# A change to a kernel

A Trainium2 kernel in Tile. Each change is traced through the code before it is run; then its result is given, and at the end why.

## The reference

~~~python
import math
import jax, jax.numpy as jnp
from jax import lax
import numpy as np
D_MODEL = 1024
BATCH = 1
SEQ = 512
DEPTH = 2
EXPAND = 2
BRANCH = EXPAND * D_MODEL
N_HEADS = 16
QK_HALF = 64
V_DIM = 2 * QK_HALF
QK_WIDTH = N_HEADS * 2 * QK_HALF
N_MIXERS = 2
CHUNK = 128
SGU_GROUPS = 16
SGU_GROUP_DIM = BRANCH // SGU_GROUPS
N_BUCKETS = 32
MAX_DISTANCE = 128
Q_BLOCK = 128
EPS = 1e-6
N_ATTN = (DEPTH + 1) // 2
N_SGU = DEPTH // 2
kernel_name = "hybrid_diffattn_chunked_sgu"
def rms_norm(x, g):
    xf = x.astype(jnp.float32)
    y = xf * lax.rsqrt(jnp.mean(xf * xf, axis=-1, keepdims=True) + EPS)
    return (y * g.astype(jnp.float32)).astype(x.dtype)
def t5_bucket(rel):
    n = jnp.maximum(-rel, 0)
    max_exact = N_BUCKETS // 2
    nf = jnp.maximum(n, 1).astype(jnp.float32)
    large = max_exact + (jnp.log(nf / max_exact) / math.log(MAX_DISTANCE / max_exact)
                         * (N_BUCKETS - max_exact)).astype(jnp.int32)
    large = jnp.minimum(large, N_BUCKETS - 1)
    return jnp.where(n < max_exact, n, large)
def diff_attention_branch(h, w_in, lq1, lk1, lq2, lk2, subln_g, rel_bias, lam_init):
    B, S, _ = h.shape
    proj = h @ w_in
    q = proj[..., :QK_WIDTH].reshape(B, S, N_HEADS, 2, QK_HALF)
    k = proj[..., QK_WIDTH:2 * QK_WIDTH].reshape(B, S, N_HEADS, 2, QK_HALF)
    v = proj[..., 2 * QK_WIDTH:2 * QK_WIDTH + BRANCH].reshape(B, S, N_HEADS, V_DIM)
    gate = proj[..., 2 * QK_WIDTH + BRANCH:]
    lam = (jnp.exp(jnp.sum(lq1.astype(jnp.float32) * lk1.astype(jnp.float32)))
           - jnp.exp(jnp.sum(lq2.astype(jnp.float32) * lk2.astype(jnp.float32))) + lam_init)
    q = q.transpose(3, 0, 2, 1, 4)
    k = k.transpose(3, 0, 2, 1, 4)
    v = v.transpose(0, 2, 1, 3)
    k1, k2 = k[0], k[1]
    nb = S // Q_BLOCK
    qb = q.reshape(2, B, N_HEADS, nb, Q_BLOCK, QK_HALF).transpose(3, 0, 1, 2, 4, 5)
    k_pos = jnp.arange(S, dtype=jnp.int32)
    scale = QK_HALF ** -0.5
    table = rel_bias.astype(jnp.float32)
    def block(args):
        i, q_i = args
        q_pos = i * Q_BLOCK + jnp.arange(Q_BLOCK, dtype=jnp.int32)
        rel = k_pos[None, :] - q_pos[:, None]
        bias = table[t5_bucket(rel)].transpose(2, 0, 1)
        causal = rel <= 0
        def probs(qq, kk):
            s = jnp.einsum('bhqd,bhkd->bhqk', qq, kk).astype(jnp.float32) * scale + bias
            s = jnp.where(causal, s, -jnp.inf)
            return jax.nn.softmax(s, axis=-1)
        a = probs(q_i[0], k1) - lam * probs(q_i[1], k2)
        return jnp.einsum('bhqk,bhkd->bhqd', a.astype(v.dtype), v)
    o = lax.map(block, (jnp.arange(nb, dtype=jnp.int32), qb))
    o = o.transpose(1, 0, 3, 2, 4).reshape(B, S, N_HEADS, V_DIM)
    o = rms_norm(o, subln_g) * (1.0 - lam_init)
    o = o.reshape(B, S, BRANCH)
    return o * jax.nn.silu(gate)
def spatial_gating_branch(h, w_in, v_gain, w_s, b_s):
    B, S, _ = h.shape
    proj = h @ w_in
    u = proj[..., :BRANCH]
    v = rms_norm(proj[..., BRANCH:2 * BRANCH], v_gain)
    gate = proj[..., 2 * BRANCH:]
    v = v.reshape(B, S // CHUNK, CHUNK, SGU_GROUPS, SGU_GROUP_DIM)
    causal = jnp.tril(jnp.ones((CHUNK, CHUNK), dtype=bool))
    w = jnp.where(causal[None], w_s, jnp.zeros((), w_s.dtype))
    y = jnp.einsum('gts,bcsgd->bctgd', w, v) + b_s.T[:, :, None]
    y = y.reshape(B, S, BRANCH)
    return u * y * jax.nn.silu(gate)
def setup_inputs(seed: int = 0) -> dict:
    key = jax.random.key(seed)
    ks = jax.random.split(key, 17)
    f32 = jnp.float32
    n = lambda k, shape, s: jax.random.normal(k, shape, f32) * s
    return {
        "x": n(ks[0], (BATCH, SEQ, D_MODEL), 1.0),
        "rel_bias": n(ks[1], (N_BUCKETS, N_HEADS), 0.5),
        "attn_norm": 1.0 + n(ks[2], (N_ATTN, D_MODEL), 0.02),
        "attn_w_in": n(ks[3], (N_ATTN, D_MODEL, 2 * QK_WIDTH + 2 * BRANCH), D_MODEL ** -0.5),
        "attn_lam_q1": n(ks[4], (N_ATTN, QK_HALF), 0.1),
        "attn_lam_k1": n(ks[5], (N_ATTN, QK_HALF), 0.1),
        "attn_lam_q2": n(ks[6], (N_ATTN, QK_HALF), 0.1),
        "attn_lam_k2": n(ks[7], (N_ATTN, QK_HALF), 0.1),
        "attn_subln": 1.0 + n(ks[8], (N_ATTN, V_DIM), 0.02),
        "attn_w_out": n(ks[9], (N_ATTN, BRANCH, D_MODEL), BRANCH ** -0.5),
        "sgu_norm": 1.0 + n(ks[10], (N_SGU, D_MODEL), 0.02),
        "sgu_w_in": n(ks[11], (N_SGU, D_MODEL, 3 * BRANCH), D_MODEL ** -0.5),
        "sgu_v_norm": 1.0 + n(ks[12], (N_SGU, BRANCH), 0.02),
        "sgu_w_s": n(ks[13], (N_SGU, SGU_GROUPS, CHUNK, CHUNK), CHUNK ** -0.5),
        "sgu_b_s": 1.0 + n(ks[14], (N_SGU, SGU_GROUPS, CHUNK), 0.02),
        "sgu_w_out": n(ks[15], (N_SGU, BRANCH, D_MODEL), BRANCH ** -0.5),
        "final_norm": 1.0 + n(ks[16], (D_MODEL,), 0.02),
    }
def reference(x, rel_bias, attn_norm, attn_w_in, attn_lam_q1, attn_lam_k1, attn_lam_q2,
              attn_lam_k2, attn_subln, attn_w_out, sgu_norm, sgu_w_in, sgu_v_norm, sgu_w_s,
              sgu_b_s, sgu_w_out, final_norm):
    for i in range(DEPTH):
        j = i // N_MIXERS
        if i % N_MIXERS == 0:
            lam_init = 0.8 - 0.6 * math.exp(-0.3 * i)
            h = rms_norm(x, attn_norm[j])
            y = diff_attention_branch(h, attn_w_in[j], attn_lam_q1[j], attn_lam_k1[j],
                                      attn_lam_q2[j], attn_lam_k2[j], attn_subln[j],
                                      rel_bias, lam_init)
            x = x + y @ attn_w_out[j]
        else:
            h = rms_norm(x, sgu_norm[j])
            y = spatial_gating_branch(h, sgu_w_in[j], sgu_v_norm[j], sgu_w_s[j], sgu_b_s[j])
            x = x + y @ sgu_w_out[j]
    return rms_norm(x, final_norm)
_drawn_inputs = setup_inputs
def setup_inputs(seed=0):
    import zlib
    import numpy as np
    out = dict(_drawn_inputs(seed))
    spreads = {}
    factors = {'attn_lam_k1': 3.421,
     'attn_lam_q2': 3.625,
     'attn_subln': 5.257,
     'sgu_norm': 3.438,
     'sgu_v_norm': 8.0,
     'sgu_b_s': 6.214,
     'final_norm': 2.856}
    for name, (base, spread) in spreads.items():
        noise = np.random.default_rng([zlib.crc32(name.encode()), seed]).standard_normal(out[name].shape)
        drawn = base * np.exp(spread * noise) if base else spread * noise
        out[name] = __import__('jax').numpy.asarray(drawn.astype(out[name].dtype))
    for name, factor in factors.items():
        out[name] = (out[name] * factor).astype(out[name].dtype)
    return out
~~~

## The kernel

This version passes the check below. Lines that stand in the diff are not repeated here, as marked.

~~~python
import math
from contextlib import ExitStack
import numpy as np
import concourse.bass as bass
import concourse.tile as tile
from concourse import mybir
from concourse.masks import make_identity
F32 = mybir.dt.float32
F32R = mybir.dt.float32r
I32 = mybir.dt.int32
AF = mybir.ActivationFunctionType
ALU = mybir.AluOpType
P = 128
D = 1024
S = 512
BR = 2048
NH = 16
HALF = 64
NB = S // P
KD = D // P
KB = BR // P
NBUCK = 32
MAXD = 128
EPS = 1e-6
LAM_INIT = 0.8 - 0.6 * math.exp(0.0)
NEG = -3.0e38
TLEN = 640
def bucket_onehot():
    n = (S - 1) - np.arange(TLEN)
    nn = np.maximum(n, 0)
    half = NBUCK // 2
    nf = np.maximum(nn, 1).astype(np.float32)
    large = half + (
        np.log(nf / np.float32(half)) / np.float32(math.log(MAXD / half)) * np.float32(NBUCK - half)
    ).astype(np.int32)
    large = np.minimum(large, NBUCK - 1)
    b = np.where(nn < half, nn, large)
    b = np.where(n < 0, NBUCK, b)
    oh = np.zeros((NBUCK + 1, TLEN), np.float32)
    oh[b, np.arange(TLEN)] = 1.0
    return oh
def build(ctx, tc, x, rel_bias, attn_norm, w_in, lq1, lk1, lq2, lk2, subln, w_out,
          sgu_norm, sgu_w_in, sgu_v_norm, sgu_w_s, sgu_b_s, sgu_w_out, final_norm, onehot, out):
    nc = tc.nc
    def pool(name, bufs, **kw):
        return ctx.enter_context(tc.tile_pool(name=name, bufs=bufs, **kw))
    const = pool("const", 1)
# ... lines 48 to 82 stand in the diff
    for i, t in enumerate((lq1, lk1, lq2, lk2)):
        nc.scalar.dma_start(lt[:, i, :], t.broadcast_to([P, HALF]))
    lj = stp.tile([P, HALF], F32, name="lj")
    ls = const.tile([P, 2], F32, name="ls")
    for i in range(2):
        nc.vector.tensor_tensor_reduce(out=lj, in0=lt[:, 2 * i, :], in1=lt[:, 2 * i + 1, :], scale=1.0,
# ... lines 89 to 94 stand in the diff
    oh = stp.tile([NBUCK + 1, TLEN], F32, name="oh")
    nc.scalar.dma_start(oh, onehot)
    tb = dram.tile([NH, TLEN], F32, name="tb")
    tbs = stp.tile([NH, TLEN], F32, name="tbs")
    for c in range(2):
        pt = bank("pt")
        sl = slice(c * (TLEN // 2), (c + 1) * (TLEN // 2))
        nc.tensor.matmul(pt[0:NH, 0:TLEN // 2], lhsT=tabx, rhs=oh[:, sl], start=True, stop=True)
# ... lines 103 to 209 stand in the diff
                pr = ps.rearrange("p (b n) -> p b n", b=NB)
                if which == 0:
                    pr = pr[:, :, ::-1]
# ... lines 213 to 314 stand in the diff
    vrs = const.tile([P, NB], F32, name="vrs")
    nc.vector.tensor_reduce(vs, vss, mybir.AxisListType.X, ALU.add)
# ... lines 317 to 361 stand in the diff
def kernel(**inputs):
    import concourse.bacc as bacc
    from concourse.bass_utils import run_bass_kernel_spmd
    nc = bacc.Bacc("TRN2", target_bir_lowering=False, num_devices=1)
    arrays, args = {}, []
    named = [(n, np.ascontiguousarray(inputs[n])) for n in _INS] + [("onehot", bucket_onehot())]
    for name, a in named:
        arrays[f"in_{name}"] = a
        args.append(nc.dram_tensor(f"in_{name}", a.shape, mybir.dt.from_np(a.dtype), kind="ExternalInput").ap())
    args.append(nc.dram_tensor("out_y", (1, S, D), F32, kind="ExternalOutput").ap())
    with tile.TileContext(nc) as tc, ExitStack() as ctx:
        build(ctx, tc, *args)
    r = run_bass_kernel_spmd(nc, [arrays], core_ids=[0])
    return r.results[0]["out_y"]
~~~

## The check

Each version is built for the chip and then run in the instruction-level simulator with its race detector on. The run must end, and the outputs must be finite and agree with the reference within bounds. A version can fail by a data race, a semaphore race, a deadlock, NaN or inf, wrong values, a read of memory that it has not written, or a refusal by the build. The simulator fills memory that was never written with NaN and refuses most reads of bytes that still belong to an earlier tile. Tile gives a tile its slot at its first write; tiles of one tag take their slots in the order in which the code first writes them, while other ready work may be reordered; a deadlock over slots is found when the kernel is built.

## Change 1, to the kernel above

~~~diff
--- before.py
+++ after.py
@@ -48,35 +48,165 @@
     wraw = pool("wraw", 2)
     wsp = pool("wsp", 2)
     act = pool("act", 1)
-    wk = pool("wk", 2)
     small = pool("small", 3)
     psum = pool("psum", 8, space=bass.MemoryType.PSUM)
     dram = pool("dram", 1, space=bass.MemoryType.DRAM)
-    def bank(name="ps"):
+    def bank(name):
         return psum.tile([P, S], F32, tag="ps", name=name)
+    def in_src(w, n0):
+        return w[0, :, n0:n0 + 2 * P].rearrange("(k p) n -> p k n", p=P), [KD, 2 * P]
+    def out_src(w, m, c):
+        return w[0, c * S:(c + 1) * S, m * S:(m + 1) * S].rearrange("(k p) n -> p k n", p=P), [4, S]
+    chunks = []
+    for c in range(NH // 2):
+        chunks.append(in_src(w_in, 3 * BR + c * 2 * P))
+    for p in range(NH // 2):
+        for base in (2 * BR, 0, BR):
+            chunks.append(in_src(w_in, base + p * 2 * P))
+    for m in range(2):
+        for c in range(4):
+            chunks.append(out_src(w_out, m, c))
+    for c in range(NH // 2):
+        chunks.append(in_src(sgu_w_in, BR + c * 2 * P))
+    for c in range(NH // 2):
+        for base in (2 * BR, 0):
+            chunks.append(in_src(sgu_w_in, base + c * 2 * P))
+    for m in range(2):
+        for c in range(4):
+            chunks.append(out_src(sgu_w_out, m, c))
+    raws, splits = {}, {}
+    PIECES = 4
+    def load(i):
+        if i < len(chunks) and i not in raws:
+            src, shape = chunks[i]
+            raws[i] = wraw.tile([P] + shape, F32, tag="raw", name="raw")
+            nc.sync.dma_start(raws[i], src)
+    def split(i, piece):
+        if i >= len(chunks):
+            return
+        load(i)
+        shape = chunks[i][1]
+        if i not in splits:
+            splits[i] = [wsp.tile([P] + shape, F32R, tag=t, name=t) for t in ("hi", "lo")] + [0]
+        hi, lo, done = splits[i]
+        if piece < done:
+            return
+        splits[i][2] = piece + 1
+        n = shape[0] // PIECES
+        sl = slice(piece * n, (piece + 1) * n)
+        nc.scalar.copy(hi[:, sl], raws[i][:, sl])
+        nc.vector.tensor_tensor(lo[:, sl], raws[i][:, sl], hi[:, sl].bitcast(F32), ALU.subtract)
+    class Chunk:
+        def __init__(self, i, n):
+            for p in range(PIECES):
+                split(i, p)
+            load(i + 1)
+            self.i, self.n, self.t = i, n, 0
+            self.hi, self.lo = splits[i][0], splits[i][1]
+        def tick(self):
+            self.t += 1
+            for p in range(PIECES):
+                if self.t >= self.n * (p + 1) // (PIECES + 1):
+                    split(self.i + 1, p)
     xr = const.tile([P, NB, D], F32, name="xr")
     xv = x[0].rearrange("(b p) d -> p b d", p=P)
     for b in range(NB):
         nc.sync.dma_start(xr[:, b, :], xv[:, b, :])
+    load(0)
+    gb = const.tile([P, 2, D], F32, name="gb")
+    nc.scalar.dma_start(gb[:, 0, :], attn_norm.broadcast_to([P, D]))
     ident = const.tile([P, P], F32, name="ident")
     make_identity(nc, ident)
     flip = const.tile([P, P], F32, name="flip")
     nc.vector.tensor_copy(flip, ident[:, ::-1])
-    NV = KD + KD + KB + 1
-    vecs = const.tile([NV, P], F32, name="vecs")
-    nc.scalar.dma_start(vecs[0:KD], attn_norm.rearrange("o (k p) -> (o k) p", p=P))
-    nc.scalar.dma_start(vecs[KD:2 * KD], sgu_norm.rearrange("o (k p) -> (o k) p", p=P))
-    nc.scalar.dma_start(vecs[2 * KD:2 * KD + KB], sgu_v_norm.rearrange("o (k p) -> (o k) p", p=P))
-    nc.scalar.dma_start(vecs[2 * KD + KB:NV], subln)
-    pv = bank("pv")
-    nc.tensor.transpose(pv[:, 0:NV], vecs, ident[0:NV, 0:NV])
-    cols = const.tile([P, NV], F32, name="cols")
-    nc.vector.tensor_copy(cols, pv[:, 0:NV])
-    g1 = cols[:, 0:KD]
-    g2 = cols[:, KD:2 * KD]
-    gv = cols[:, 2 * KD:2 * KD + KB]
-    gsub = const.tile([P, 1], F32, name="gsub")
-    nc.vector.tensor_scalar(gsub, cols[:, NV - 1:NV], 1.0 - LAM_INIT, None, ALU.mult)
+    def rsqrt(dst, ssum, n, scale):
+        v = small.tile([P, n], F32, name=f"rv{n}")
+        y = small.tile([P, n], F32, name=f"ry{n}")
+        u = small.tile([P, n], F32, name=f"ru{n}")
+        nc.vector.tensor_scalar(v, ssum, scale, EPS, ALU.mult, ALU.add)
+        nc.vector.tensor_scalar(y.bitcast(I32), v.bitcast(I32), -0.5, 1597463007.0, ALU.mult, ALU.add)
+        for it in range(4):
+            nc.vector.scalar_tensor_tensor(u, v, -0.5, y, ALU.mult, ALU.mult)
+            nc.vector.tensor_tensor(u, u, y, ALU.mult)
+            nc.vector.scalar_tensor_tensor(dst if it == 3 else y, u, 1.5, y, ALU.add, ALU.mult)
+    hT = [act.tile([P, KD, S], F32R, name=f"hT{i}") for i in range(2)]
+    yT = act.tile([P, KB, S], F32, name="yT")
+    junk = act.tile([P, S], F32, name="junk")
+    xs = act.tile([P, D], F32, name="xs")
+    sq = [[const.tile([P, 2], F32, name=f"sq{r}_{b}") for b in range(NB)] for r in range(3)]
+    def square(r, b, m):
+        nc.scalar.activation(junk, xr[:, b, m * S:(m + 1) * S], AF.Square, accum_out=sq[r][b][:, m:m + 1])
+    def row_scale(r, b):
+        ss = small.tile([P, 1], F32, name="ss")
+        rs = small.tile([P, 1], F32, name="rs")
+        nc.vector.tensor_tensor(ss, sq[r][b][:, 0:1], sq[r][b][:, 1:2], ALU.add)
+        rsqrt(rs, ss, 1, 1.0 / D)
+        return rs
+    def norm_rows(r, b):
+        rs = row_scale(r, b)
+        nc.vector.scalar_tensor_tensor(xs, xr[:, b, :], rs, gb[:, r, :], ALU.mult, ALU.mult)
+        sl = slice(b * P, (b + 1) * P)
+        for q in range(KD // 4):
+            pt = bank("ptx")
+            for j in range(4):
+                k = 4 * q + j
+                nc.tensor.transpose(pt[:, j * P:(j + 1) * P], xs[:, k * P:(k + 1) * P], ident)
+            pq = pt.rearrange("p (j n) -> p j n", n=P)
+            nc.scalar.copy(hT[0][:, 4 * q:4 * q + 4, sl], pq)
+            nc.vector.tensor_tensor(hT[1][:, 4 * q:4 * q + 4, sl], pq, hT[0][:, 4 * q:4 * q + 4, sl].bitcast(F32),
+                                    ALU.subtract)
+    def proj_t(ps, w, c):
+        cs = slice(c * P, (c + 1) * P)
+        for k in range(KD):
+            nc.tensor.matmul(ps, lhsT=w.hi[:, k, cs], rhs=hT[0][:, k, :], start=(k == 0), stop=False)
+            nc.tensor.matmul(ps, lhsT=w.hi[:, k, cs], rhs=hT[1][:, k, :], start=False, stop=False)
+            nc.tensor.matmul(ps, lhsT=w.lo[:, k, cs], rhs=hT[0][:, k, :], start=False, stop=(k == KD - 1))
+            w.tick()
+            yield
+    def proj_n(ps, w, b):
+        bs = slice(b * P, (b + 1) * P)
+        for k in range(KD):
+            nc.tensor.matmul(ps, lhsT=hT[0][:, k, bs], rhs=w.hi[:, k, :], start=(k == 0), stop=False)
+            nc.tensor.matmul(ps, lhsT=hT[0][:, k, bs], rhs=w.lo[:, k, :], start=False, stop=False)
+            nc.tensor.matmul(ps, lhsT=hT[1][:, k, bs], rhs=w.hi[:, k, :], start=False, stop=(k == KD - 1))
+            if k % 2:
+                w.tick()
+                yield
+    def out_half(i0, m, store, cs=range(4), acc=None, finish=None):
+        for c in cs:
+            w = Chunk(i0 + c, 16)
+            yh, yl = store(c)
+            for i in range(4):
+                k = 4 * c + i
+                nc.scalar.copy(yh[:, i], yT[:, k, :])
+                nc.vector.tensor_tensor(yl[:, i], yT[:, k, :], yh[:, i].bitcast(F32), ALU.subtract)
+            for b in range(NB):
+                bs = slice(b * P, (b + 1) * P)
+                for j in range(4):
+                    k = 4 * c + j
+                    nc.tensor.matmul(acc[b], lhsT=yh[:, j, bs], rhs=w.hi[:, j, :], start=(k == 0), stop=False)
+                    nc.tensor.matmul(acc[b], lhsT=yh[:, j, bs], rhs=w.lo[:, j, :], start=False, stop=False)
+                    nc.tensor.matmul(acc[b], lhsT=yl[:, j, bs], rhs=w.hi[:, j, :], start=False, stop=(k == KB - 1))
+                    w.tick()
+                    yield
+                if c == 3:
+                    finish(b)
+    def run(g):
+        for _ in g:
+            pass
+    def hT_store(c):
+        o = 4 * (c % 2)
+        return hT[0][:, o:o + 4, :], hT[1][:, o:o + 4, :]
+    def residual(r, m, acc):
+        def finish(b):
+            ms = slice(m * S, (m + 1) * S)
+            nc.vector.tensor_tensor(xr[:, b, ms], acc[b], xr[:, b, ms], ALU.add)
+            square(r, b, m)
+        return finish
+    for b in range(NB):
+        for m in range(2):
+            square(0, b, m)
+        norm_rows(0, b)
     setup = tc.tile_pool(name="setup", bufs=1)
     stp = setup.__enter__()
     lt = stp.tile([P, 4, HALF], F32, name="lt")
@@ -89,6 +219,17 @@
                                        scalar=0.0, op0=ALU.mult, op1=ALU.add, accum_out=ls[:, i:i + 1])
     le = const.tile([P, 2], F32, name="le")
     neglam = const.tile([P, 1], F32, name="neglam")
+    NV = KB + 1
+    vecs = stp.tile([NV, P], F32, name="vecs")
+    nc.scalar.dma_start(vecs[0:KB], sgu_v_norm.rearrange("o (k p) -> (o k) p", p=P))
+    nc.scalar.dma_start(vecs[KB:NV], subln)
+    pv = bank("pv")
+    nc.tensor.transpose(pv[:, 0:NV], vecs, ident[0:NV, 0:NV])
+    cols = const.tile([P, NV], F32, name="cols")
+    nc.vector.tensor_copy(cols, pv[:, 0:NV])
+    gv = cols[:, 0:KB]
+    gsub = const.tile([P, 1], F32, name="gsub")
+    nc.vector.tensor_scalar(gsub, cols[:, KB:NV], 1.0 - LAM_INIT, None, ALU.mult)
     tabx = stp.tile([NBUCK + 1, NH], F32, name="tabx")
     nc.vector.memset(tabx[NBUCK:NBUCK + 1], NEG)
     nc.scalar.dma_start(tabx[0:NBUCK], rel_bias)
@@ -103,107 +244,33 @@
         nc.vector.tensor_copy(tbs[:, sl], pt[0:NH, 0:TLEN // 2])
     nc.scalar.dma_start(tb, tbs)
     setup.__exit__(None, None, None)
-    def rsqrt(dst, ssum, n, scale):
-        v = small.tile([P, n], F32, name=f"rv{n}")
-        y = small.tile([P, n], F32, name=f"ry{n}")
-        u = small.tile([P, n], F32, name=f"ru{n}")
-        nc.vector.tensor_scalar(v, ssum, scale, EPS, ALU.mult, ALU.add)
-        nc.vector.tensor_scalar(y.bitcast(I32), v.bitcast(I32), -0.5, 1597463007.0, ALU.mult, ALU.add)
-        for it in range(4):
-            nc.vector.scalar_tensor_tensor(u, v, -0.5, y, ALU.mult, ALU.mult)
-            nc.vector.tensor_tensor(u, u, y, ALU.mult)
-            nc.vector.scalar_tensor_tensor(dst if it == 3 else y, u, 1.5, y, ALU.add, ALU.mult)
-    hT = [act.tile([P, KD, S], F32R, name=f"hT{i}") for i in range(2)]
-    def norm_rows(b, gcol):
-        ss = small.tile([P, 1], F32, name="ss")
-        rs = small.tile([P, 1], F32, name="rs")
-        xs = wk.tile([P, D], F32, name="xs", bufs=1)
-        nc.scalar.activation(xs, xr[:, b, :], AF.Square, accum_out=ss)
-        rsqrt(rs, ss, 1, 1.0 / D)
-        nc.vector.tensor_scalar(xs, xr[:, b, :], rs, None, ALU.mult)
-        for q in range(KD // 4):
-            pt = bank("ptx")
-            for j in range(4):
-                k = 4 * q + j
-                nc.tensor.transpose(pt[:, j * P:(j + 1) * P], xs[:, k * P:(k + 1) * P], ident)
-            for j in range(4):
-                k = 4 * q + j
-                sl = slice(b * P, (b + 1) * P)
-                nc.scalar.activation(hT[0][:, k, sl], pt[:, j * P:(j + 1) * P], AF.Copy, scale=gcol[:, k:k + 1])
-                nc.vector.scalar_tensor_tensor(hT[1][:, k, sl], pt[:, j * P:(j + 1) * P], gcol[:, k:k + 1],
-                                               hT[0][:, k, sl].bitcast(F32), ALU.mult, ALU.subtract)
-    def split_w(src, shape):
-        raw = wraw.tile([P] + shape, F32, tag="raw", name="raw")
-        nc.sync.dma_start(raw, src)
-        hi = wsp.tile([P] + shape, F32R, tag="hi", name="hi")
-        lo = wsp.tile([P] + shape, F32R, tag="lo", name="lo")
-        n = shape[0] // 2
-        for i in range(2):
-            sl = slice(i * n, (i + 1) * n)
-            nc.scalar.copy(hi[:, sl], raw[:, sl])
-            nc.vector.tensor_tensor(lo[:, sl], raw[:, sl], hi[:, sl].bitcast(F32), ALU.subtract)
-        return hi, lo
-    def in_chunk(w, n0):
-        return split_w(w[0, :, n0:n0 + 2 * P].rearrange("(k p) n -> p k n", p=P), [KD, 2 * P])
-    def proj_t(ps, w, c):
-        cs = slice(c * P, (c + 1) * P)
-        for k in range(KD):
-            nc.tensor.matmul(ps, lhsT=w[0][:, k, cs], rhs=hT[0][:, k, :], start=(k == 0), stop=False)
-            nc.tensor.matmul(ps, lhsT=w[0][:, k, cs], rhs=hT[1][:, k, :], start=False, stop=False)
-            nc.tensor.matmul(ps, lhsT=w[1][:, k, cs], rhs=hT[0][:, k, :], start=False, stop=(k == KD - 1))
-    def proj_n(ps, w, b):
-        bs = slice(b * P, (b + 1) * P)
-        for k in range(KD):
-            nc.tensor.matmul(ps, lhsT=hT[0][:, k, bs], rhs=w[0][:, k, :], start=(k == 0), stop=False)
-            nc.tensor.matmul(ps, lhsT=hT[0][:, k, bs], rhs=w[1][:, k, :], start=False, stop=False)
-            nc.tensor.matmul(ps, lhsT=hT[1][:, k, bs], rhs=w[0][:, k, :], start=False, stop=(k == KD - 1))
-    yT = act.tile([P, KB, S], F32, name="yT")
-    def out_proj(w):
-        with ExitStack() as octx:
-            out_proj_in(octx, w)
-    def out_proj_in(ctx, w):
-        yp = ctx.enter_context(tc.tile_pool(name="yp", bufs=2))
-        for m in range(2):
-            ms = slice(m * S, (m + 1) * S)
-            acc = [bank(f"acc{b}") for b in range(NB)]
-            for c in range(KB // 4):
-                wh, wl = split_w(w[0, c * S:(c + 1) * S, ms].rearrange("(k p) n -> p k n", p=P), [4, S])
-                yh = yp.tile([P, 4, S], F32R, name="yh")
-                yl = yp.tile([P, 4, S], F32R, name="yl")
-                for i in range(2):
-                    ks = slice(4 * c + 2 * i, 4 * c + 2 * i + 2)
-                    ii = slice(2 * i, 2 * i + 2)
-                    nc.scalar.copy(yh[:, ii], yT[:, ks, :])
-                    nc.vector.tensor_tensor(yl[:, ii], yT[:, ks, :], yh[:, ii].bitcast(F32), ALU.subtract)
-                for b in range(NB):
-                    bs = slice(b * P, (b + 1) * P)
-                    for j in range(4):
-                        k = 4 * c + j
-                        nc.tensor.matmul(acc[b], lhsT=yh[:, j, bs], rhs=wh[:, j, :], start=(k == 0), stop=False)
-                        nc.tensor.matmul(acc[b], lhsT=yh[:, j, bs], rhs=wl[:, j, :], start=False, stop=False)
-                        nc.tensor.matmul(acc[b], lhsT=yl[:, j, bs], rhs=wh[:, j, :], start=False, stop=(k == KB - 1))
-            for b in range(NB):
-                nc.vector.tensor_tensor(xr[:, b, ms], acc[b], xr[:, b, ms], ALU.add)
-    scope = tc.tile_pool(name="att", bufs=2)
-    att = scope.__enter__()
-    for b in range(NB):
-        norm_rows(b, g1)
     for c in range(NH // 2):
-        w = in_chunk(w_in, 3 * BR + c * 2 * P)
+        w = Chunk(c, 16)
         for j in range(2):
             ps = bank("psg")
-            proj_t(ps, w, j)
+            run(proj_t(ps, w, j))
             nc.scalar.activation(yT[:, 2 * c + j, :], ps, AF.Silu)
     nc.scalar.activation(le, ls, AF.Exp)
     nc.vector.tensor_tensor(neglam, le[:, 1:2], le[:, 0:1], ALU.subtract)
     nc.vector.tensor_scalar(neglam, neglam, -LAM_INIT, None, ALU.add)
+    scope = tc.tile_pool(name="att", bufs=2)
+    att = scope.__enter__()
+    QKV = {}
     def project_pair(p):
+        i0 = NH // 2 + 3 * p
+        w = Chunk(i0, 16)
+        v = att.tile([P, NB, 2 * P], F32, name="v")
+        for bb in range(2):
+            ps = bank("psv")
+            for i in range(2):
+                yield from proj_n(ps[:, i * 2 * P:(i + 1) * 2 * P], w, 2 * bb + i)
+            nc.scalar.copy(v[:, 2 * bb:2 * bb + 2, :], ps.rearrange("p (b n) -> p b n", b=2))
         qk = []
         for which in range(2):
-            w = in_chunk(w_in, which * BR + p * 2 * P)
+            w = Chunk(i0 + 1 + which, 16)
             for j in range(2):
                 ps = bank("psqk")
-                proj_t(ps, w, j)
+                yield from proj_t(ps, w, j)
                 th = att.tile([P, NB, P], F32R, tag="qkh", name="qkh", bufs=6)
                 tl = att.tile([P, NB, P], F32R, tag="qkl", name="qkl", bufs=6)
                 sc = HALF ** -0.5 if which == 0 else 1.0
@@ -213,102 +280,141 @@
                 nc.scalar.activation(th, pr, AF.Copy, scale=sc)
                 nc.vector.scalar_tensor_tensor(tl, pr, sc, th.bitcast(F32), ALU.mult, ALU.subtract)
                 qk.append((th, tl))
-        w = in_chunk(w_in, 2 * BR + p * 2 * P)
-        v = att.tile([P, NB, 2 * P], F32, name="v")
-        for bb in range(2):
-            ps = bank("psv")
-            for i in range(2):
-                proj_n(ps[:, i * 2 * P:(i + 1) * 2 * P], w, 2 * bb + i)
-            nc.scalar.copy(v[:, 2 * bb:2 * bb + 2, :], ps.rearrange("p (b n) -> p b n", b=2))
-        return qk, v
-    def attention(h, q, k, v):
-        j = h % 2
-        bias = att.tile([P, S], F32, name="bias")
-        nc.gpsimd.dma_start(bias, bass.AP(tensor=tb.tensor, offset=tb.offset + h * TLEN, ap=[[1, P], [1, S]]))
-        po = bank("po")
-        ssq = small.tile([P, NB], F32, name="ssq")
-        for i in range(NB):
+        QKV[p] = qk, v
+    class Head:
+        def __init__(self, h):
+            self.h = h
+            qk, self.v = QKV[h // 2]
+            self.q, self.k = qk[h % 2], qk[2 + h % 2]
+        def scores(self, i):
+            q, k = self.q, self.k
+            if i == 0:
+                self.bias = att.tile([P, S], F32, name="bias")
+                nc.gpsimd.dma_start(self.bias, bass.AP(tensor=tb.tensor, offset=tb.offset + self.h * TLEN,
+                                                       ap=[[1, P], [1, S]]))
+                self.po = None
+                self.e = {}
             n = (i + 1) * P
             nn = max(n, 2 * P)
-            e = []
             nm = small.tile([P, 2], F32, name="nm")
             l = small.tile([P, 2], F32, name="l")
+            ps = [bank("pss") for _ in range(2)]
+            for t, (a, c) in enumerate(((0, 0), (0, 1), (1, 0))):
+                for f in range(2):
+                    fs = slice(f * HALF, (f + 1) * HALF)
+                    nc.tensor.matmul(ps[f][:, 0:nn], lhsT=q[a][fs, i, :],
+                                     rhs=k[c][fs].rearrange("p b n -> p (b n)")[:, 0:nn],
+                                     start=(t == 0), stop=(t == 2))
+            e = [att.tile([P, S], F32, tag=f"e{f}", name=f"e{f}", bufs=3) for f in range(2)]
             for f in range(2):
-                fs = slice(f * HALF, (f + 1) * HALF)
-                ps = bank("pss")
-                for t, (a, c) in enumerate(((0, 0), (0, 1), (1, 0))):
-                    nc.tensor.matmul(ps[:, 0:nn], lhsT=q[a][fs, i, :], rhs=k[c][fs].rearrange("p b n -> p (b n)")[:, 0:nn],
-                                     start=(t == 0), stop=(t == 2))
-                ef = att.tile([P, S], F32, tag=f"e{f}", name=f"e{f}")
-                nc.vector.tensor_tensor_reduce(out=ef[:, 0:n], in0=ps[:, 0:n], in1=bias[:, S - n:S], scale=-1.0,
-                                               scalar=-NEG, op0=ALU.add, op1=ALU.min, accum_out=nm[:, f:f + 1])
-                nc.scalar.activation(ef[:, 0:n], ef[:, 0:n], AF.Exp, scale=-1.0, bias=nm[:, f:f + 1],
+                nc.vector.tensor_tensor_reduce(out=e[f][:, 0:n], in0=ps[f][:, 0:n], in1=self.bias[:, S - n:S],
+                                               scale=-1.0, scalar=-NEG, op0=ALU.add, op1=ALU.min,
+                                               accum_out=nm[:, f:f + 1])
+                nc.scalar.activation(e[f][:, 0:n], e[f][:, 0:n], AF.Exp, scale=-1.0, bias=nm[:, f:f + 1],
                                      accum_out=l[:, f:f + 1])
-                e.append(ef)
             r = small.tile([P, 2], F32, name="r")
             r2 = small.tile([P, 1], F32, name="r2")
             nc.vector.reciprocal(r, l)
             nc.vector.tensor_tensor(r2, r[:, 1:2], neglam, ALU.mult)
             nc.vector.tensor_scalar(e[0][:, 0:n], e[0][:, 0:n], r[:, 0:1], None, ALU.mult)
             nc.vector.scalar_tensor_tensor(e[0][:, 0:n], e[1][:, 0:n], r2, e[0][:, 0:n], ALU.mult, ALU.add)
+            self.e[i] = e[0]
+        def flip(self, i):
+            n = (i + 1) * P
             pa = bank("pa")
             for b in range(i + 1):
-                nc.tensor.transpose(pa[:, b * P:(b + 1) * P], e[0][:, b * P:(b + 1) * P], ident)
-            at = att.tile([P, S], F32, name="at")
-            nc.vector.tensor_copy(at[:, 0:n], pa[:, 0:n])
+                nc.tensor.transpose(pa[:, b * P:(b + 1) * P], self.e[i][:, b * P:(b + 1) * P], ident)
+            self.at = att.tile([P, S], F32, name="at")
+            nc.scalar.copy(self.at[:, 0:n], pa[:, 0:n])
+        def values(self, i):
+            if i == 0:
+                self.po = bank("po")
+                self.ssq = small.tile([P, NB], F32, name="ssq")
+                self.on = att.tile([P, NB, P], F32, name="on")
+            j = self.h % 2
+            po = self.po[:, i * P:(i + 1) * P]
             for b in range(i + 1):
-                nc.tensor.matmul(po[:, i * P:(i + 1) * P], lhsT=at[:, b * P:(b + 1) * P],
-                                 rhs=v[:, b, j * P:(j + 1) * P], start=(b == 0), stop=(b == i))
-        on = att.tile([P, NB, P], F32, name="on")
-        for i in range(NB):
-            nc.scalar.activation(on[:, i, :], po[:, i * P:(i + 1) * P], AF.Square, accum_out=ssq[:, i:i + 1])
-        rs = small.tile([P, NB], F32, name="rso")
-        rsqrt(rs, ssq, NB, 1.0 / P)
-        nc.vector.tensor_tensor(on, po.rearrange("p (b n) -> p b n", b=NB),
-                                rs.unsqueeze(2).broadcast_to([P, NB, P]), ALU.mult)
-        pt = bank("pto")
-        for i in range(NB):
-            nc.tensor.transpose(pt[:, i * P:(i + 1) * P], on[:, i, :], flip)
-        nc.vector.scalar_tensor_tensor(yT[:, h, :], pt, gsub, yT[:, h, :], ALU.mult, ALU.mult)
-    prev = None
-    for p in range(NH // 2 + 1):
-        cur = project_pair(p) if p < NH // 2 else None
-        if prev is not None:
-            qk, v = prev
-            for j in range(2):
-                attention(2 * (p - 1) + j, qk[j], qk[2 + j], v)
-        prev = cur
+                nc.tensor.matmul(po, lhsT=self.at[:, b * P:(b + 1) * P], rhs=self.v[:, b, j * P:(j + 1) * P],
+                                 start=(b == 0), stop=(b == i))
+            if i == NB - 1:
+                for ii in range(NB):
+                    nc.scalar.activation(self.on[:, ii, :], self.po[:, ii * P:(ii + 1) * P], AF.Square,
+                                         accum_out=self.ssq[:, ii:ii + 1])
+                rs = small.tile([P, NB], F32, name="rso")
+                rsqrt(rs, self.ssq, NB, 1.0 / P)
+                nc.vector.tensor_tensor(self.on, self.po.rearrange("p (b n) -> p b n", b=NB),
+                                        rs.unsqueeze(2).broadcast_to([P, NB, P]), ALU.mult)
+        def close(self):
+            pt = bank("pto")
+            for i in range(NB):
+                nc.tensor.transpose(pt[:, i * P:(i + 1) * P], self.on[:, i, :], flip)
+            nc.vector.scalar_tensor_tensor(yT[:, self.h, :], pt, gsub, yT[:, self.h, :], ALU.mult, ALU.mult)
+    def attention_steps(heads):
+        items = [(hd, i) for hd in heads for i in range(NB)]
+        slots = [[] for _ in range(len(items) + 4)]
+        for t, (hd, i) in enumerate(items):
+            slots[t].append((2, hd.scores, (i,)))
+            slots[t + 1].append((0, hd.flip, (i,)))
+            slots[t + 2].append((1, hd.values, (i,)))
+            if i == NB - 1:
+                slots[t + 4].append((3, hd.close, ()))
+        return [[(f, a) for _, f, a in sorted(sl, key=lambda z: z[0])] for sl in slots]
+    def interleave(slots, filler, units):
+        n = len(slots)
+        done = 0
+        for t, sl in enumerate(slots):
+            for f, a in sl:
+                f(*a)
+            want = units * (t + 1) // n
+            while done < want:
+                if next(filler, StopIteration) is StopIteration:
+                    break
+                done += 1
+        run(filler)
+    run(project_pair(0))
+    for p in range(1, NH // 2):
+        interleave(attention_steps([Head(2 * p - 2), Head(2 * p - 1)]), project_pair(p), 48)
+    i0 = NH // 2 + 3 * (NH // 2)
+    acc = [bank(f"acc{b}") for b in range(NB)]
+    interleave(attention_steps([Head(NH - 2), Head(NH - 1)]), out_half(i0, 0, hT_store, range(3), acc), 48)
     scope.__exit__(None, None, None)
-    out_proj(w_out)
+    run(out_half(i0, 0, hT_store, [3], acc, residual(1, 0, acc)))
+    yps = tc.tile_pool(name="yp", bufs=2)
+    yp = yps.__enter__()
+    def yp_store(c):
+        return [yp.tile([P, 4, S], F32R, tag=t, name=t) for t in ("yh", "yl")]
+    acc = [bank(f"acc{b}") for b in range(NB)]
+    nc.scalar.dma_start(gb[:, 1, :], sgu_norm.broadcast_to([P, D]))
+    run(out_half(i0 + 4, 1, yp_store, range(4), acc, residual(1, 1, acc)))
+    yps.__exit__(None, None, None)
     for b in range(NB):
-        norm_rows(b, g2)
-    scope = tc.tile_pool(name="sgu", bufs=1)
-    sg_pool = scope.__enter__()
-    wst = sg_pool.tile([P, KB, P], F32, name="wst")
-    wsn = sg_pool.tile([P, KB, P], F32, name="wsn")
-    nc.scalar.dma_start(wsn, sgu_w_s[0].rearrange("g t s -> t g s"))
-    nc.gpsimd.affine_select(wsn, wsn, pattern=[[0, KB], [-1, P]], compare_op=ALU.is_ge, fill=0.0, base=0,
-                            channel_multiplier=1)
+        norm_rows(1, b)
+    scope = tc.tile_pool(name="sgu", bufs=2)
+    sp = scope.__enter__()
+    wst = sp.tile([P, KB, P], F32, name="wst", bufs=1)
     for q in range(KB // 4):
+        wsn = sp.tile([P, 4, P], F32, name="wsn")
+        nc.scalar.dma_start(wsn, sgu_w_s[0, 4 * q:4 * q + 4].rearrange("g t s -> t g s"))
+        nc.gpsimd.affine_select(wsn, wsn, pattern=[[0, 4], [-1, P]], compare_op=ALU.is_ge, fill=0.0, base=0,
+                                channel_multiplier=1)
         pt = bank("ptw")
         for j in range(4):
-            nc.tensor.transpose(pt[:, j * P:(j + 1) * P], wsn[:, 4 * q + j, :], ident)
+            nc.tensor.transpose(pt[:, j * P:(j + 1) * P], wsn[:, j, :], ident)
         nc.vector.tensor_copy(wst[:, 4 * q:4 * q + 4, :], pt.rearrange("p (g t) -> p g t", t=P))
-    bs_bc = sg_pool.tile([P, KB * P], F32, name="bs_bc")
+    bs_bc = sp.tile([P, KB * P], F32, name="bs_bc", bufs=1)
     nc.scalar.dma_start(bs_bc, sgu_b_s.rearrange("o g t -> o (g t)").broadcast_to([P, KB * P]))
-    vn = sg_pool.tile([P, NB, BR], F32, name="vn")
+    i0 += 8
+    vn = sp.tile([P, NB, BR], F32, name="vn", bufs=1)
     vss = const.tile([P, NB, BR // (2 * P)], F32, name="vss")
     for c in range(BR // (2 * P)):
-        w = in_chunk(sgu_w_in, BR + c * 2 * P)
+        w = Chunk(i0 + c, 16)
         for bb in range(2):
             ps = bank("psv2")
             for i in range(2):
-                b = 2 * bb + i
-                proj_n(ps[:, i * 2 * P:(i + 1) * 2 * P], w, b)
+                run(proj_n(ps[:, i * 2 * P:(i + 1) * 2 * P], w, 2 * bb + i))
             for i in range(2):
-                b = 2 * bb + i
-                jk = sg_pool.tile([P, 2 * P], F32, name="jk", bufs=2)
-                nc.scalar.activation(jk, ps[:, i * 2 * P:(i + 1) * 2 * P], AF.Square, accum_out=vss[:, b, c:c + 1])
+                nc.scalar.activation(junk[:, 0:2 * P], ps[:, i * 2 * P:(i + 1) * 2 * P], AF.Square,
+                                     accum_out=vss[:, 2 * bb + i, c:c + 1])
             nc.vector.tensor_copy(vn[:, 2 * bb:2 * bb + 2, c * 2 * P:(c + 1) * 2 * P],
                                   ps.rearrange("p (b n) -> p b n", b=2))
     vs = small.tile([P, NB], F32, name="vs")
@@ -317,45 +423,47 @@
     rsqrt(vrs, vs, NB, 1.0 / BR)
     for b in range(NB):
         nc.vector.tensor_scalar(vn[:, b, :], vn[:, b, :], vrs[:, b:b + 1], None, ALU.mult)
+    i0 += 8
     for c in range(KB // 2):
-        wu = in_chunk(sgu_w_in, c * 2 * P)
-        pu = []
+        w = Chunk(i0 + 2 * c, 16)
+        sg = []
         for j in range(2):
-            ps = bank("psu")
-            proj_t(ps, wu, j)
-            pu.append(ps)
-        wg = in_chunk(sgu_w_in, 2 * BR + c * 2 * P)
+            ps = bank("psgt")
+            run(proj_t(ps, w, j))
+            sg.append(sp.tile([P, S], F32, name="sg", bufs=3))
+            nc.scalar.activation(sg[j], ps, AF.Silu)
+        w = Chunk(i0 + 2 * c + 1, 16)
         for j in range(2):
             g = 2 * c + j
-            ps = bank("psgt")
-            proj_t(ps, wg, j)
-            sg = sg_pool.tile([P, S], F32, name="sg", bufs=2)
-            nc.scalar.activation(sg, ps, AF.Silu)
-            ug = sg_pool.tile([P, S], F32, name="ug", bufs=2)
-            nc.vector.tensor_tensor(ug, pu[j], sg, ALU.mult)
             py = bank("psy")
             for b in range(NB):
                 nc.tensor.matmul(py[:, b * P:(b + 1) * P], lhsT=vn[:, b, g * P:(g + 1) * P], rhs=wst[:, g, :],
                                  start=True, stop=True)
-            yb = sg_pool.tile([P, NB, P], F32, name="yb", bufs=2)
+            yb = sp.tile([P, NB, P], F32, name="yb")
             bb = bs_bc[:, g * P:(g + 1) * P].unsqueeze(1).broadcast_to([P, NB, P])
             nc.vector.scalar_tensor_tensor(yb, py.rearrange("p (b t) -> p b t", b=NB), gv[:, g:g + 1], bb,
                                            ALU.mult, ALU.add)
-            nc.vector.tensor_tensor(yT[:, g, :], yb.rearrange("p b t -> p (b t)"), ug, ALU.mult)
+            ybf = yb.rearrange("p b t -> p (b t)")
+            nc.vector.tensor_tensor(ybf, ybf, sg[j], ALU.mult)
+            ps = bank("psu")
+            run(proj_t(ps, w, j))
+            nc.vector.tensor_tensor(yT[:, g, :], ps, ybf, ALU.mult)
+    i0 += 16
     scope.__exit__(None, None, None)
-    out_proj(sgu_w_out)
-    fp = ctx.enter_context(tc.tile_pool(name="fp", bufs=1))
-    fin = fp.tile([P, D], F32, name="fin")
+    yps = tc.tile_pool(name="yp2", bufs=2)
+    yp = yps.__enter__()
+    fin = yp.tile([P, D], F32, name="fin", bufs=1)
     nc.scalar.dma_start(fin, final_norm.rearrange("(o d) -> o d", o=1).broadcast_to([P, D]))
+    acc = [bank(f"acc{b}") for b in range(NB)]
+    run(out_half(i0, 0, hT_store, range(4), acc, residual(2, 0, acc)))
+    acc = [bank(f"acc{b}") for b in range(NB)]
+    run(out_half(i0 + 4, 1, yp_store, range(4), acc, residual(2, 1, acc)))
     ov = out[0].rearrange("(b p) d -> p b d", p=P)
     for b in range(NB):
-        ss = small.tile([P, 1], F32, name="ssf")
-        rs = small.tile([P, 1], F32, name="rsf")
-        xs = wk.tile([P, D], F32, name="xs", bufs=1)
-        nc.scalar.activation(xs, xr[:, b, :], AF.Square, accum_out=ss)
-        rsqrt(rs, ss, 1, 1.0 / D)
+        rs = row_scale(2, b)
         nc.vector.scalar_tensor_tensor(xr[:, b, :], xr[:, b, :], rs, fin, ALU.mult, ALU.mult)
         nc.sync.dma_start(ov[:, b, :], xr[:, b, :])
+    yps.__exit__(None, None, None)
 _INS = ["x", "rel_bias", "attn_norm", "attn_w_in", "attn_lam_q1", "attn_lam_k1", "attn_lam_q2", "attn_lam_k2",
         "attn_subln", "attn_w_out", "sgu_norm", "sgu_w_in", "sgu_v_norm", "sgu_w_s", "sgu_b_s", "sgu_w_out",
         "final_norm"]
~~~

### Trace

1. The diff, in order.
 - `wk` goes; a `chunks` list is added, with `raws`/`splits` (tags `raw`, `hi`, `lo`) and class `Chunk` with a prefetching `tick`.
 - `gb` [P,2,D] replaces the gain columns `g1`, `g2`. `junk` and `sq` are new, and `xs` moves to `act`. `norm_rows`, `proj_t`, `proj_n`, `out_half` are rewritten, the last three as generators.
 - `vecs` shrinks to [17,P] and moves to `setup`.
 - Attention becomes class `Head` with `scores`, `flip`, `values`, `close`, scheduled by `attention_steps` and mixed with projections by `interleave`.
 - The first output half overlaps the last heads. SGU computes the gate before u; `wsn` is cut in four; `sg` has 3 buffers; the tail uses `yp2`.

2. Do the chunk indices match their users? Gates are 0..7. Pair p starts at 8+3p in the order 2·BR, 0, BR; `project_pair` takes `Chunk(i0)` for v, then `Chunk(i0 + 1 + which)` for q and k. Output chunks are 32..39, and `i0` = 8+24 = 32. SGU v is 40..47, gate/u pairs 48..63, output 64..71. The increments 8, 8, 16 reach 40, 48, 64. All agree.

3. Does the prefetch complete in order? With n=16, `self.n * (p + 1) // (PIECES + 1)` gives 3, 6, 9, 12. `proj_t` ticks 8 times per call over two calls; `proj_n` 4 times over four; `out_half` 16 times. Each reaches 12, so pieces 0..3 of chunk i+1 are split in order, and `Chunk.__init__` fills any gap. Pieces are 8/4=2 or 4/4=1 rows. Two raw slots hold i and i+1; `load(i + 2)` comes only at Chunk i+1, after the splits of i. At chunk 71, `if i >= len(chunks)` returns. Hi/lo of i+1 take the slot of i-1, whose matmuls all precede Chunk i.

4. Normalisation. `square(r, b, m)` writes column m of `sq[r][b]`. `row_scale` reads both columns: for r=0 after both calls, for r=1 and r=2 after both residual halves. `gb[:, 0, :]` is loaded before `norm_rows(0, b)` and `gb[:, 1, :]` before `norm_rows(1, b)`. `xs` is SBUF fp32 and the scalar `rs` is [P,1]; the gain is applied before the transpose, the same product. `gv` now starts at column 0 and `gsub` at 16, as `vecs[KB:NV]` loads it.

5. Space at its peak, in SGU, bytes per partition with small tiles padded to 32. `wraw` 16384, `wsp` 32768, `act` 32768+32768+2048+4096 = 71680. `const`: xr 16384, gb 8192, ident and flip 1024, sq 384, ls/le/neglam 96, cols 96, gsub 32, vss 128, vrs 32, total 26368. `small`: 15 tags × 3 × 32 = 1440. `sgu`: wst 8192, wsn 4096, bs_bc 8192, vn 32768, sg 6144, yb 4096 = 63488. Sum 212128, against about 212,800 (the Trainium skill's SBUF page gives about 208 KiB usable on trn2). It fits by about 700 bytes, a thin margin. `att` is v 8192, qkh and qkl 24576, bias 4096, e0 and e1 12288, at 4096, on 4096 = 57344, which is smaller.

6. PSUM slots in the last interleave: `acc` 4, `po` 1, `pa` 1, `pss` 2, which is 8. Can they wait in a ring? `pss` frees after the reduce, `pa` after its copy into `at`, `po` after `self.on` is written; the readers of `pss` and `pa` need no bank requested later, and those of `po` wait for later `pa` and `pss` banks, which free in this way. `pto` comes after the other operations of its step, when earlier short-lived banks can drain. No cycle appears.

7. `qkh` has 6 slots and each pair needs 4. A pair has 48 units over 12 steps, 4 per step; v takes 16. The first new q tile is written at step 6, the second at step 8, the third (seventh tile) at step 10. The old pair's `scores` all lie in steps 0..7, so slots are released by earlier code.

8. Accumulation groups. `scores` interleaves f=0 and f=1 in separate banks, so neither `start` clears the other's bits and the two row tiles never share a bank. `values` closes each group of `po` before the next starts; a later `start` clears bits, not data, by the PSUM page of the Trainium skill. `acc` groups each own a bank.

9. Is every yT row ready for the early output half? `range(3)` reads rows 0..11; heads 0..13 are closed by then, as the last `close` is at slot 7+4=11 of 12. Rows 12..15 wait for `[3]`, after the interleave. In `close`, the name `flip` resolves to the constant tile, since method names are not in a method's scope.

10. The state a head carries between steps: `self.e[i]` is keyed by i, but `self.at` is one attribute. Item t adds `flip` to slot t+1 and `values` to slot t+2, and the list is `sorted(sl, key=lambda z: z[0])` with flip 0, values 1, scores 2, close 3. By hand for the first head:
 - slot 0: scores(0).
 - slot 1: flip(0) sets `self.at` = at0; scores(1).
 - slot 2: flip(1) sets `self.at` = at1; then values(0) runs.
 - slot 3: flip(2) sets at2; then values(1).
 - slot 4: flip(3) sets at3; then values(2); scores(0) of the next head.
 - slot 5: flip(0) of the next head, another object; values(3) reads at3.

11. Does something save at0 for values(0)? Its matmul takes `lhsT=self.at[:, b * P:(b + 1) * P]`, and Python reads the attribute at the call, after flip(1) rebound it. So values(0) multiplies v block 0 by the transposed probabilities of query block 1; values(1) uses block 2's, values(2) block 3's. Only i=3 is right. at0, at1 and at2 never reach `po`.

12. Is that read of unwritten bytes? values(i) reads columns 0..(i+1)·128 of at(i+1), and `nc.scalar.copy(self.at[:, 0:n], pa[:, 0:n])` wrote (i+2)·128 of them. All are written, live and finite. Tile orders the read after that copy, so there is no race either. The sum of squares stays positive and EPS is added, so no NaN arises.

13. Size of the error: query rows 0..383 of every head receive another block's weights, cut to the first i+1 key blocks. Row normalisation does not restore the direction, and `subln` is scaled by 5.257, so the branch strongly moves the residual.

14. SGU: `sg` 3 buffers for two live; `ybf` is an SBUF view written in place by equal access; `ps` of u is the one PSUM input of its multiply. The product u·y·silu(gate) is kept.

15. Weighing: the margin of about 700 bytes is the only build risk, and it closes on the sum. The overwritten `self.at` happens on every schedule, because it is fixed by Python order. The forecast is a build that succeeds and a run that ends with finite but wrong outputs.

Verdict before the run: it gives wrong values (chance of passing: 4 in 100).

### Result

The version gave wrong values.

~~~text
output 0 (1, 512, 1024): relative error 1.183e+00 (under 2e-2 is asked for); farthest at (0, 383, 73): 6.151636600494385 for -12.797887802124023
~~~

## Trying a fix

Steps 10 and 11 found it. The relative error 1.183e+00 and the farthest element, row 383, agree: that row ends query block 2, whose `self.at` was rebound. A repair must keep each block's tile reachable; keying it by `i`, as `self.e` is, keeps the schedule's order.

~~~diff
--- before.py
+++ after.py
@@ -295,4 +295,5 @@
                 self.po = None
                 self.e = {}
+                self.at = {}
             n = (i + 1) * P
             nn = max(n, 2 * P)
@@ -325,6 +326,6 @@
             for b in range(i + 1):
                 nc.tensor.transpose(pa[:, b * P:(b + 1) * P], self.e[i][:, b * P:(b + 1) * P], ident)
-            self.at = att.tile([P, S], F32, name="at")
-            nc.scalar.copy(self.at[:, 0:n], pa[:, 0:n])
+            self.at[i] = att.tile([P, S], F32, name="at")
+            nc.scalar.copy(self.at[i][:, 0:n], pa[:, 0:n])
         def values(self, i):
             if i == 0:
@@ -335,5 +336,5 @@
             po = self.po[:, i * P:(i + 1) * P]
             for b in range(i + 1):
-                nc.tensor.matmul(po, lhsT=self.at[:, b * P:(b + 1) * P], rhs=self.v[:, b, j * P:(j + 1) * P],
+                nc.tensor.matmul(po, lhsT=self.at[i][:, b * P:(b + 1) * P], rhs=self.v[:, b, j * P:(j + 1) * P],
                                  start=(b == 0), stop=(b == i))
             if i == NB - 1:
~~~

Each `values(i)` now reads the tile that `flip(i)` filled. At most two `at` tiles are live, and `att` has two buffers: `flip(i + 2)` reuses the slot of block i one step after `values(i)` in the code. Space and PSUM requests stay as they were. The new wait of the third copy on earlier matmuls closes no cycle. The remaining risk is a value error elsewhere that the large one hid. Chance of passing: 93 in 100.

The patched version passed the check.

The patched version passed, which confirms the cause, the value path through `at`, and that the third copy's new wait closes no cycle in the build; it was not run on a chip. The patch cures the fault and gives up nothing of the change: `flip` still precedes `values` in a slot. `self.e` is already keyed, and `self.on` and `self.po` are made once per head, so no other place needs mending.

## Why change 1 failed

The rule comes from the code: Python looks up `self.at` when the instruction is emitted, so the operand is whatever the name holds then. Tile orders the accesses to the tile it is given and cannot know that another was meant. Before the change, `at` was a local name, filled and read in the same pass of the loop over `i`. A chip would compute the same wrong product, since the operand is fixed in the program.

The trace in hindsight. The forecast was right. Step 10 decided it by writing out the slots, and step 11 showed that nothing saves at0. The last sentence of step 11 is false for two of its three tiles: at1 and at2 do reach `po`, in the columns of query blocks 0 and 1, as the same step says just before; only at0 is never read. The recount gives 212128 bytes in the SGU phase, about 700 below the limit of about 212,800, and new q and k tiles first written at steps 6, 8 and 10. The failing run reached its outputs, and so did the patched version, which settles the doubts about space in step 5 and about PSUM slots in step 6 for the build and the simulator. Step 13's judgement that the error would be large was an estimate, and the run bears it out.

To carry over. When a loop body is split into software-pipelined stages, list for each value handed between stages how many later producers run before its consumer is emitted. A value kept in one Python attribute must not be rebound in that interval, whatever number of buffers its tile has.
